# A change to a kernel

A Trainium2 kernel in Tile for eight cores. Each change is traced through the code before it is run; then its result is given, and at the end why.

## The inputs

From the reference program:

~~~python
D_MODEL = 2048
BATCH = 1
SEQ = 256
DEPTH = 1
MLA_HEADS = 8
Q_LORA = 512
KV_LORA = 512
QK_NOPE = 128
QK_ROPE = 64
V_DIM = 128
ROPE_THETA = 10000.0
Q_BLOCK = 128
DIL_HEADS = 8
DIL_DIM = 128
DIL_PATTERNS = ((128, 1), (512, 4), (2048, 16))
DIL_BLOCK = 64
N_BRANCH = 2
D_FF = -(-8 * D_MODEL // (3 * 256)) * 256
RMS_EPS = 1e-6
NEG_INF = -1e30
D_IN = Q_LORA + KV_LORA + QK_ROPE + 3 * DIL_HEADS * DIL_DIM + N_BRANCH * D_MODEL
kernel_name = "hybrid_mla_dilated_gated_encoder"
_drawn_inputs = setup_float32
def setup_float32(seed: int = 0) -> dict:
    key = jax.random.key(0)
    ks = jax.random.split(key, 22)
    def dense(k, fan_in, fan_out):
        return jax.random.normal(k, (DEPTH, fan_in, fan_out), jnp.float32) * fan_in ** -0.5
    def gain(k, n):
        return 1.0 + 0.05 * jax.random.normal(k, (DEPTH, n), jnp.float32)
    return {
        "x": jax.random.normal(ks[0], (BATCH, SEQ, D_MODEL), jnp.float32),
        "g_mix": gain(ks[1], D_MODEL),
        "w_in": dense(ks[2], D_MODEL, D_IN),
        "b_gate": 0.02 * jax.random.normal(ks[3], (DEPTH, N_BRANCH * D_MODEL), jnp.float32),
        "g_cq": gain(ks[4], Q_LORA),
        "w_uq": dense(ks[5], Q_LORA, MLA_HEADS * (QK_NOPE + QK_ROPE)),
        "g_ckv": gain(ks[6], KV_LORA),
        "w_ukv": dense(ks[7], KV_LORA, MLA_HEADS * (QK_NOPE + V_DIM)),
        "g_q_nope": gain(ks[8], QK_NOPE),
        "g_q_rope": gain(ks[9], QK_ROPE),
        "g_k_nope": gain(ks[10], QK_NOPE),
        "g_k_rope": gain(ks[11], QK_ROPE),
        "g_q_dil": gain(ks[12], DIL_DIM),
        "g_k_dil": gain(ks[13], DIL_DIM),
        "w_o_mla": dense(ks[14], MLA_HEADS * V_DIM, D_MODEL),
        "w_o_dil": dense(ks[15], DIL_HEADS * DIL_DIM, D_MODEL),
        "w_o": dense(ks[16], D_MODEL, D_MODEL),
        "g_ffn": gain(ks[17], D_MODEL),
        "w_gate_up": dense(ks[18], D_MODEL, 2 * D_FF),
        "w_down": dense(ks[19], D_FF, D_MODEL),
    }
def setup_float32(seed=0):
    import zlib
    import numpy as np
    out = dict(_drawn_inputs(seed))
    spreads = {}
    factors = {'g_mix': 3.71,
     'b_gate': 8.0,
     'g_cq': 8.0,
     'g_ckv': 8.0,
     'g_q_nope': 8.0,
     'g_q_rope': 8.0,
     'g_k_nope': 8.0,
     'g_k_rope': 8.0,
     'g_q_dil': 8.0,
     'g_k_dil': 8.0,
     'g_ffn': 7.393}
    for name, (base, spread) in spreads.items():
        noise = np.random.default_rng([zlib.crc32(name.encode()), seed]).standard_normal(out[name].shape)
        drawn = base * np.exp(spread * noise) if base else spread * noise
        out[name] = __import__('jax').numpy.asarray(drawn.astype(out[name].dtype))
    for name, factor in factors.items():
        out[name] = (out[name] * factor).astype(out[name].dtype)
    return out
def setup_inputs():
    return {k: jnp.asarray(v).astype(jnp.bfloat16) for k, v in setup_float32(0).items()}
~~~

## The kernel

This version passes the check below.

~~~python
import numpy as np
from concourse import mybir
import concourse.bass as bass
from concourse.libnrt import TRN2_NUM_CORES_PER_NODE
from concourse.replica_groups import get_cc_xor_peer_info
F32 = mybir.dt.float32
F16 = mybir.dt.float16
BF = mybir.dt.bfloat16
ACT = mybir.ActivationFunctionType
ALU = mybir.AluOpType
AX = mybir.AxisListType
EPS = 1e-6
CORES = ("core_a", "core_b", "hbm")
def input_shard_spec():
    col = (None, None, CORES)
    return {
        "w_uq": col,
        "w_ukv": col,
        "w_o_mla": col,
        "w_o_dil": col,
        "w_o": col,
        "w_down": col,
        "g_ffn": (None, CORES),
    }
def _consts():
    inv = (np.float32(10000.0) ** (-np.arange(0, 64, 2, dtype=np.float32) / np.float32(64))).astype(np.float32)
    ang = np.arange(256, dtype=np.float32)[:, None] * inv[None, :]
    cos, sin = np.cos(ang).astype(np.float32), np.sin(ang).astype(np.float32)
    rope = np.concatenate([cos, cos, -sin, sin], axis=1).reshape(2, 128, 128).transpose(1, 0, 2).reshape(128, 256)
    i = np.arange(256)
    d = np.abs(i[:, None] - i[None, :])
    cnt = (d <= 64).astype(np.float64) + (d % 4 == 0) + (d % 16 == 0)
    bias = np.stack([
        np.where(cnt > 0, -(2.0 ** -(h + 1)) * d + np.log(np.maximum(cnt, 1)), -1e30) for h in range(8)
    ]).astype(np.float32)
    return np.eye(128, dtype=np.float16), np.ascontiguousarray(rope), np.ascontiguousarray(bias)
def kernel(tc, ins, outs):
    with tc.manual_schedule(engines={mybir.EngineType.PE, mybir.EngineType.SP, mybir.EngineType.Activation, mybir.EngineType.DVE, mybir.EngineType.Pool}):
        _kernel(tc, ins, outs)
def _kernel(tc, ins, outs):
    nc = tc.nc
    out = outs[0]
    id_np, rope_np, bias_np = _consts()
    id_d = nc.inline_tensor(id_np, name="id_tab")
    rope_d = nc.inline_tensor(rope_np, name="rope_tab")
    bias_d = nc.inline_tensor(bias_np, name="bias_tab")
    PE, V, A, G = nc.tensor, nc.vector, nc.scalar, nc.gpsimd
    with tc.sbuf_pool(name="sb", bufs=1) as sb, tc.psum_pool(name="ps", bufs=1) as pp:
        def ps(bank, shape, dt=F32):
            return pp.tile(shape, dt, name=f"ps{bank}", tag=f"b{bank}")
        SYNC = mybir.DependencyInfo(mybir.DependencyClass.Sync, mybir.DependencyReason.DATA)
        id16 = sb.tile([128, 128], F16, name="id16")
        xt = sb.tile([128, 2, 2048], BF, name="xt", tag="wo")
        xv = ins["x"][0].rearrange("(b p) c -> p b c", p=128)
        nc.sync.dma_start(out=xt[:, 0, :], in_=xv[:, 0, :])
        A.dma_start(out=id16[:], in_=id_d[:, :])
        A.dma_start(out=xt[:, 1, :], in_=xv[:, 1, :])
        vec = sb.tile([16, 128], BF, name="vec")
        vec2 = sb.tile([18, 128], BF, name="vec2")
        rows = lambda n: ins[n][0].rearrange("(a b) -> a b", b=128)
        A.dma_start(out=vec[:], in_=rows("g_mix"))
        pid = nc.sync.partition_id()
        par = V.partition_id() % 2
        own, other = par * 128, (1 - par) * 128
        G.dma_start(out=vec2[0:4, :], in_=rows("g_cq"))
        G.dma_start(out=vec2[4:8, :], in_=rows("g_ckv"))
        for i, n in enumerate(("g_q_dil", "g_k_dil", "g_q_nope", "g_k_nope")):
            G.dma_start(out=vec2[8 + i:9 + i, :], in_=rows(n))
        G.dma_start(out=vec2[12:14, :], in_=rows("g_ffn"))
        grow = sb.tile([1, 128], BF, name="grow")
        G.dma_start(out=grow[:, 0:64], in_=ins["g_q_rope"][0:1, :])
        G.dma_start(out=grow[:, 64:128], in_=ins["g_k_rope"][0:1, :])
        win = ins["w_in"][0].rearrange("(k p) c -> p k c", p=128)
        wc = sb.tile([128, 16, 128], BF, name="wc", tag="wc")
        reg = sb.tile([128, 15360], BF, name="reg")
        wqk = reg[:, 0:4096].rearrange("p (k c) -> p k c", k=8)
        wv = reg[:, 4096:6144].rearrange("p (k c) -> p k c", k=8)
        wg = reg[:, 7168:15360].rearrange("p (k s c) -> p k s c", k=16, s=2)
        wkr = sb.tile([128, 16, 8], BF, name="wkr")
        wuq = sb.tile([128, 4, 192], BF, name="wuq")
        wukv = sb.tile([128, 4, 256], BF, name="wukv")
        bias = sb.tile([128, 2, 256], F32, name="bias", tag="bias")
        rope = sb.tile([128, 2, 128], F32, name="rope")
        wod = sb.tile([128, 8, 256], BF, name="wod")
        woa = sb.tile([128, 8, 256], BF, name="woa", tag="woa")
        xr = sb.tile([128, 2, 256], BF, name="xr")
        wgu0 = sb.tile([128, 16, 2, 320], BF, name="wgu0")
        wgu1 = reg[:, 0:12288].rearrange("p (k s c) -> p k s c", k=16, s=2)
        wdn = sb.tile([128, 8, 5, 256], BF, name="wdn")
        done = []
        W = 4
        def load(out, in_, after=None):
            d = nc.sync.dma_start(out=out, in_=in_)
            if len(done) >= W:
                tc.add_manual_dep(d.ins, done[-W].ins.name, SYNC, reason="queue depth")
            if after is not None:
                tc.add_manual_dep(d.ins, after.ins.name, SYNC, reason="queue order")
            done.append(d)
        def halves(n=2):
            return [slice(h * (16 // n), (h + 1) * (16 // n)) for h in range(n)]
        for ks in halves():
            load(wc[:, ks, :], win[:, ks, bass.ds(pid * 128, 128)])
        bg = ins["b_gate"][0].rearrange("(s c) -> s c", s=2)
        load(vec2[14:18, :], bg[:, bass.ds(pid * 256, 256)].rearrange("s (a b) -> s a b", b=128))
        def load_pair(dst, j, after=None):
            load(dst, win[:, bass.ds(pid % 2 * 8, 8), bass.ds(pid // 2 * 256 + (1088 + 1024 * j), 256)], after)
        def load_g(s):
            for ks in halves():
                load(wg[:, ks, s, :], win[:, ks, bass.ds(pid * 256 + (4160 + 2048 * s), 256)])
        for j in range(2):
            load_pair(wqk[:, :, j * 256:(j + 1) * 256], j)
        load(wkr[:], win[:, :, bass.ds(pid * 8 + 1024, 8)])
        load(wuq[:], ins["w_uq"][0].rearrange("(k p) c -> p k c", p=128))
        load(wukv[:], ins["w_ukv"][0].rearrange("(k p) c -> p k c", p=128))
        qkm = sb.tile([128, 4, 256], F16, name="qkm")
        epsc = sb.tile([128, 1], F32, name="epsc")
        ones = sb.tile([128, 128], F32, name="ones")
        onesb = sb.tile([128, 128], BF, name="onesb")
        warm = sb.tile([128, 512], BF, name="warm")
        V.memset(warm[:], 0.0)
        V.memset(epsc[:], EPS)
        V.memset(ones[:], 1.0)
        V.memset(onesb[:], 1.0)
        V.memset(qkm[:], 0.0)
        A.preload_act_table_set("natural_log_exp_and_others")
        idbf = sb.tile([128, 128], BF, name="idbf")
        call = sb.tile([128, 8, 128], F32, name="call")
        call16 = call[:].bitcast(F16)
        callb = call[:].bitcast(BF)
        cst = sb.tile([128, 8, 18], F32, name="cst")
        stall = sb.tile([128, 8, 2], F32, name="stall")
        oall = [sb.tile([128, 8, 256], BF, name=f"oall{i}") for i in range(2)]
        zall = [sb.tile([128, 8, 256], BF, name=f"zall{i}") for i in range(2)]
        h2 = sb.tile([128, 2, 8, 256], BF, name="h2")
        a5 = sb.tile([128, 8, 256], BF, name="a5")
        o2 = sb.tile([64, 8, 256], BF, name="o2")
        rqk = sb.tile([128, 2, 2, 128], F16, name="rqk")
        rv = sb.tile([128, 2, 128], F16, name="rv")
        h2all = [h2[:, i] for i in range(2)]
        aall = [oall[0][:], oall[1][:], zall[0][:], zall[1][:], callb, a5[0:64]]
        outall = [h2[:, i] for i in range(2)]
        stages = [call, cst, stall, *oall, *zall, h2, a5, o2, rqk, rv]
        with tc.collective(replica_groups=[list(range(8))], shared_outs=[d[:] for d in stages], sems=20) as cc:
            nsem = [0]
            def gather(dst, src):
                sem = cc.sems[nsem[0]]
                nsem[0] += 1
                inc = cc.remote_dma_broadcast_einops(dst, src, remote_sem=sem, repeat="R p f -> S p R f")
                cc.wait_inc(sem, inc, acquire=[dst])
            def swap(dst, src):
                sem = cc.sems[nsem[0]]
                nsem[0] += 1
                for arm in tc.SwitchCoreId([mybir.EngineType.Pool], n=TRN2_NUM_CORES_PER_NODE):
                    peer = get_cc_xor_peer_info(arm.logical, 1, node_id_4=arm.node_id_4)
                    cc.remote_dma(dst, src, remote_sem=sem, pid=peer.peer_pid, routing_id=peer.peer_routing_id, dma_engine_mask=peer.peer_dma_mask)
                cc.wait_inc(sem, 16, acquire=[dst])
            def keep_warm(bank, n):
                p = ps(bank, [128, 512])
                for _ in range(n):
                    PE.matmul(p[:], warm[:, 0:128], warm[:], start=True, stop=True)
            keep_warm(6, 10)
            hT = sb.tile([128, 16, 256], F16, name="hT")
            sx = sb.tile([128, 2, 2], F32, name="sx")
            rx = sb.tile([128, 2], F32, name="rx")
            dg = sb.tile([128, 2, 128], F16, name="dg")
            jka = sb.tile([128, 1024], BF, name="jka", tag="jka")
            jkv = sb.tile([128, 1152], BF, name="jkv", tag="jkv")
            def squares(tb, n):
                A.activation(jka[:, 0:n], xt[:, tb, 0:n], ACT.Square, accum_out=sx[:, tb, 0:1])
                V.scalar_tensor_tensor(jkv[:, 0:2048 - n], xt[:, tb, n:2048], 1.0, xt[:, tb, n:2048], ALU.mult, ALU.mult, accum_out=sx[:, tb, 1:2])
            def diag(tb):
                V.scalar_tensor_tensor(rx[:, tb:tb + 1], sx[:, tb, 0:1], 2048 * EPS, sx[:, tb, 1:2], ALU.add, ALU.add)
                A.activation(rx[:, tb:tb + 1], rx[:, tb:tb + 1], ACT.Ln, scale=1.0 / 2048)
                A.activation(rx[:, tb:tb + 1], rx[:, tb:tb + 1], ACT.Exp, scale=-0.5)
                A.mul(dg[:, tb, :], id16[:], rx[:, tb:tb + 1])
            def turn(tb, q, on_v):
                ts = slice(tb * 128, (tb + 1) * 128)
                p_x = ps(tb * 4 + q, [128, 4, 128])
                for j in range(4):
                    k = q * 4 + j
                    PE.matmul(p_x[:, j, :], xt[:, tb, k * 128:(k + 1) * 128], dg[:, tb, :], start=True, stop=True)
                if on_v:
                    V.tensor_tensor(hT[:, q * 4:q * 4 + 4, ts], p_x[:], gm[:, q * 4:q * 4 + 4].unsqueeze(2).broadcast_to([128, 4, 128]), ALU.mult)
                else:
                    for j in range(4):
                        k = q * 4 + j
                        A.mul(hT[:, k, ts], p_x[:, j, :], gm[:, k:k + 1])
            squares(0, 1024)
            diag(0)
            V.tensor_copy(idbf[:], id16[:])
            p_v = ps(7, [128, 16], BF)
            PE.transpose(p_v[:], vec[:], idbf[0:16, 0:16])
            gm = sb.tile([128, 16], F32, name="gm")
            squares(1, 960)
            V.tensor_copy(gm[:], p_v[:])
            diag(1)
            turn(0, 0, True)
            turn(0, 1, False)
            turn(0, 2, True)
            turn(0, 3, False)
            keep_warm(6, 4)
            turn(1, 0, True)
            turn(1, 1, False)
            turn(1, 2, True)
            turn(1, 3, True)
            def hsta(k, tb):
                return hT[:, k, tb * 128:(tb + 1) * 128]
            p_c = ps(0, [128, 256])
            for k in range(16):
                PE.matmul(p_c[:], wc[:, k, :], hT[:, k, :], start=k == 0, stop=k == 15)
            p_s = ps(1, [128, 18])
            p_v2 = ps(7, [128, 18], BF)
            PE.transpose(p_v2[:], vec2[:], idbf[0:18, 0:18])
            vT = sb.tile([128, 18], F32, name="vT")
            p_gr = ps(6, [128, 128])
            PE.matmul(p_gr[:], onesb[0:1, :], grow[:], start=True, stop=True)
            for tb in range(2):
                for k in range(16):
                    PE.matmul(p_s[:, 2 + 8 * tb:10 + 8 * tb], hsta(k, tb), wkr[:, k, :], start=k == 0, stop=k == 15)
            pay = sb.tile([128, 128], F32, name="pay")
            pay16 = pay[:].bitcast(F16)
            csq = sb.tile([128, 256], BF, name="csq")
            hown = sb.tile([128, 8, 256], F16, name="hown")
            V.tensor_copy(hown[:], hT[:, bass.ds(par * 8, 8), :])
            pay_i = V.tensor_copy(pay16, p_c[:])
            gather(call[:], pay[:])
            A.activation(csq[:], pay16, ACT.Square)
            for tb in range(2):
                PE.matmul(p_s[:, tb:tb + 1], csq[:, tb * 128:(tb + 1) * 128], onesb[:, 0:1], start=True, stop=True)
            pst = sb.tile([128, 18], F32, name="pst")
            pi = V.tensor_copy(pst[:], p_s[:])
            gather(cst[:], pst[:])
            V.tensor_copy(vT[:], p_v2[:])
            gr = sb.tile([128, 2, 64], F32, name="gr")
            A.copy(gr[:], p_gr[:].rearrange("p (a b) -> p a b", a=2))
            hb = sb.tile([128, 4], F32, name="hb")
            V.tensor_scalar(hb[:], vT[:, 14:18], 0.5, None, ALU.mult)
            gg = sb.tile([128, 2], F32, name="gg")
            V.tensor_tensor(gg[:], vT[:, 8:12:2], vT[:, 9:12:2], ALU.mult)
            wuq16 = sb.tile([128, 4, 192], F16, name="wuq16")
            wukv16 = sb.tile([128, 4, 256], F16, name="wukv16")
            def fold(k):
                V.tensor_scalar(wuq16[:, k, 0:64], wuq[:, k, 128:192], vT[:, k:k + 1], None, ALU.mult)
                V.tensor_scalar(wuq16[:, k, 64:192], wuq[:, k, 0:128], vT[:, k:k + 1], None, ALU.mult)
                V.tensor_scalar(wukv16[:, k, :], wukv[:, k, :], vT[:, 4 + k:5 + k], None, ALU.mult)
            fold(0)
            p_qk = [ps(2 + tb, [128, 2, 256]) for tb in range(2)]
            p_vd = ps(0, [128, 2, 256])
            pqk = sb.tile([128, 2, 2, 128], F16, name="pqk")
            pv_ = sb.tile([128, 2, 128], F16, name="pv_")
            def mm_qk(tb):
                for k in range(8):
                    PE.matmul(p_qk[tb][:], hown[:, k, tb * 128:(tb + 1) * 128], wqk[:, k, :].rearrange("p (j c) -> p j c", j=2), start=k == 0, stop=k == 7)
            mm_qk(0)
            for k in range(1, 4):
                fold(k)
            mm_qk(1)
            load(rope[:], rope_d[:, :].rearrange("p (b f) -> p b f", b=2), pay_i)
            load_pair(wv[:], 2, pi)
            load_g(0)
            load(bias[:], bias_d[bass.ds(pid, 1), :, :].rearrange("o (b p) f -> p (o b) f", p=128))
            load_g(1)
            load(wod[:], ins["w_o_dil"][0].rearrange("(k p) c -> p k c", p=128))
            load(woa[:], ins["w_o_mla"][0].rearrange("(k p) c -> p k c", p=128))
            ropeg = sb.tile([128, 4, 128], F32, name="ropeg")
            for i in range(2):
                for lo, hi, g0 in ((0, 64, 0), (64, 96, 32), (96, 128, 0)):
                    G.tensor_tensor(ropeg[:, 2 * i:2 * i + 2, lo:hi], rope[:, :, lo:hi], gr[:, i:i + 1, g0:g0 + hi - lo].broadcast_to([128, 2, hi - lo]), ALU.mult)
            p_m = [ps(4 + tb, [128, 448]) for tb in range(2)]
            for tb in range(2):
                for k in range(4):
                    PE.matmul(p_m[tb][:, 0:192], call16[:, k, tb * 128:(tb + 1) * 128], wuq16[:, k, :], start=k == 0, stop=k == 3)
                for k in range(4):
                    PE.matmul(p_m[tb][:, 192:448], call16[:, 4 + k, tb * 128:(tb + 1) * 128], wukv16[:, k, :], start=k == 0, stop=k == 3)
            for tb in range(2):
                for k in range(8):
                    PE.matmul(p_vd[:, tb, :], hown[:, k, tb * 128:(tb + 1) * 128], wv[:, k, :], start=k == 0, stop=k == 7)
            ms = sb.tile([128, 10], F32, name="ms")
            rm = sb.tile([128, 10], F32, name="rm")
            rn = sb.tile([128, 4, 64], F32, name="rn")
            t1 = sb.tile([128, 4, 64], F32, name="ro1")
            t2 = sb.tile([128, 4, 64], F32, name="ro2")
            vm = sb.tile([128, 2, 128], BF, name="vm")
            sqr = sb.tile([128, 2, 64], F32, name="sqr")
            mc = sb.tile([128, 2, 2], F32, name="mc")
            sqm = sb.tile([128, 2, 320], F32, name="sqm", tag="jka")
            kr = cst[:, :, 2:18].rearrange("p r (b j) -> p b r j", b=2)
            def rope_mix(i):
                ii = slice(i, i + 2)
                V.tensor_tensor(t1[:, ii], rn[:, ii], ropeg[:, ii, 0:64], ALU.mult)
                V.tensor_tensor(t2[:, ii, 0:32], rn[:, ii, 32:64], ropeg[:, ii, 64:96], ALU.mult)
                V.tensor_tensor(t2[:, ii, 32:64], rn[:, ii, 0:32], ropeg[:, ii, 96:128], ALU.mult)
                V.tensor_tensor(qkm[:, ii, 128:192], t1[:, ii], t2[:, ii], ALU.add)
            for tb in range(2):
                A.activation(sqr[:, tb, :].rearrange("p (r j) -> p r j", r=8), kr[:, tb], ACT.Square, scale=64.0 ** -0.5)
            V.tensor_reduce(mc[:], cst[:, :, 0:2].rearrange("p (g r) b -> p g b r", g=2), AX.X, ALU.add)
            V.tensor_reduce(ms[:, 8:10], sqr[:], AX.X, ALU.add)
            A.activation(rm[:, 8:10], ms[:, 8:10], ACT.Ln, bias=epsc[:])
            A.activation(rm[:, 8:10], rm[:, 8:10], ACT.Exp, scale=-0.5)
            mc2 = sb.tile([128, 2, 2], F32, name="mc2")
            V.tensor_scalar(mc2[:], mc[:], 1.0 / 512, EPS, ALU.mult, ALU.add)
            eq = sb.tile([128, 2, 3], F32, name="eq")
            for i, g in enumerate((1, 0, 0)):
                V.tensor_scalar(eq[:, :, i], mc2[:, g, :], EPS, None, ALU.mult)
            V.tensor_copy(ms[:, 6:8], mc2[:, 1, :])
            def m_squares(tb):
                A.activation(sqm[:, tb, 64:320], p_m[tb][:, 64:320], ACT.Square, scale=128.0 ** -0.5)
                A.activation(sqm[:, tb, 0:64], p_m[tb][:, 0:64], ACT.Square, scale=64.0 ** -0.5)
            def m_sums(tb):
                V.tensor_reduce(ms[:, 3 * tb + 1:3 * tb + 3], sqm[:, tb, 64:320].rearrange("p (a b) -> p a b", a=2), AX.X, ALU.add)
                V.tensor_reduce(ms[:, 3 * tb:3 * tb + 1], sqm[:, tb, 0:64], AX.X, ALU.add)
            for tb in range(2):
                V.tensor_copy(pqk[:, tb], p_qk[tb][:, :, bass.ds(other, 128)])
            swap(rqk[:], pqk[:])
            gpid = G.partition_id()
            G.tensor_copy(xr[:], xt[:, :, bass.ds(gpid * 256, 256)])
            m_squares(0)
            for tb in range(2):
                V.tensor_scalar(rn[:, 2 + tb, :].rearrange("p (r j) -> p r j", r=8), kr[:, tb], rm[:, 8 + tb:9 + tb], None, ALU.mult)
            rope_mix(2)
            m_sums(0)
            m_squares(1)
            qkd = sb.tile([128, 2, 2, 128], F16, name="qkd")
            kd = sb.tile([128, 2, 128], F16, name="kd")
            vd = sb.tile([128, 2, 128], BF, name="vd")
            md = sb.tile([128, 2, 2], F32, name="md")
            rd = sb.tile([128, 2, 2], F32, name="rd")
            sqd = sb.tile([128, 2, 2, 128], F32, name="sqd", tag="wc")
            rqs = sb.tile([128, 2], F32, name="rqs")
            for tb in range(2):
                V.tensor_tensor(qkd[:, tb], p_qk[tb][:, :, bass.ds(own, 128)], rqk[:, tb], ALU.add)
            V.tensor_copy(pv_[:], p_vd[:, :, bass.ds(other, 128)])
            swap(rv[:], pv_[:])
            for j in (1, 0):
                for tb in range(2):
                    A.activation(sqd[:, tb, j, :], qkd[:, tb, j, :], ACT.Square, scale=128.0 ** -0.5, accum_out=md[:, j, tb:tb + 1])
            A.activation(rd[:], md[:], ACT.Ln, bias=epsc[:])
            A.activation(rd[:], rd[:], ACT.Exp, scale=-0.5)
            m_sums(1)
            msv = ms[:, 0:6].rearrange("p (b i) -> p b i", b=2)
            V.tensor_tensor(msv[:, :, 0:2], msv[:, :, 0:2], eq[:, :, 1:3], ALU.add)
            V.tensor_tensor(ms[:, 2:6:3], ms[:, 2:6:3], eq[:, :, 0], ALU.add)
            A.activation(rm[:, 0:8], ms[:, 0:8], ACT.Ln)
            A.activation(rm[:, 0:8], rm[:, 0:8], ACT.Exp, scale=-0.5)
            for tb in range(2):
                V.tensor_scalar(kd[:, tb, :], qkd[:, tb, 1, :], rd[:, 1, tb:tb + 1], None, ALU.mult)
            V.tensor_scalar(rqs[:], rd[:, 0, :], 128.0 ** -0.5, None, ALU.mult)
            V.tensor_scalar(qkm[:, 0, 0:128], p_m[0][:, 64:192], rm[:, 1:2], None, ALU.mult)
            A.mul(qkm[:, 1, 0:128], p_m[1][:, 64:192], rm[:, 4:5])
            for tb in range(2):
                V.tensor_scalar(rn[:, tb, :], p_m[tb][:, 0:64], rm[:, 3 * tb:3 * tb + 1], None, ALU.mult)
            for tb in range(2):
                A.mul(qkm[:, 2 + tb, 0:128], p_m[tb][:, 192:320], rm[:, 2 + 3 * tb:3 + 3 * tb])
            rope_mix(0)
            for tb in range(2):
                A.mul(vm[:, tb, :], p_m[tb][:, 320:448], rm[:, 6 + tb:7 + tb])
            gt = sb.tile([128, 2, 2, 256], F32, name="gt")
            gorder = [(0, 0), (0, 1), (1, 0), (1, 1)]
            p_gt = {}
            def gate(i, lo, hi):
                s, ct = gorder[i]
                if lo == 0:
                    p_gt[i] = ps((1, 0, 2)[i], [128, 256])
                for k in range(lo, hi):
                    PE.matmul(p_gt[i][:], wg[:, k, s, ct * 128:(ct + 1) * 128], hT[:, k, :], start=k == 0, stop=k == 15)
            def gate_out(i, func):
                s, ct = gorder[i]
                A.activation(gt[:, s, ct, :], p_gt[i][:], func, scale=0.5, bias=hb[:, 2 * s + ct:2 * s + ct + 1])
            p_mt = [ps(7, [128, 2, 256], F16), ps(6, [128, 2, 256], F16)]
            def mtr(i, h):
                for tb in range(2):
                    PE.transpose(p_mt[h][:, i, tb * 128:(tb + 1) * 128], qkm[:, 2 * i + tb, h * 128:(h + 1) * 128], id16[:])
            mT = sb.tile([128, 2, 2, 256], F16, name="mT")
            prm = sb.tile([128, 2, 256], F16, name="prm")
            prd = sb.tile([128, 2, 256], F16, name="prd")
            td = sb.tile([128, 2, 256], F32, name="td", tag="jkv")
            sm = sb.tile([128, 4, 4], F32, name="sm")
            scm = 192.0 ** -0.5
            gate(0, 0, 8)
            p_dt = ps(2, [128, 2, 256], F16)
            for tb in range(2):
                PE.transpose(p_dt[:, 0, tb * 128:(tb + 1) * 128], qkd[:, tb, 0, :], id16[:])
            for tb in range(2):
                PE.transpose(p_dt[:, 1, tb * 128:(tb + 1) * 128], kd[:, tb, :], id16[:])
            dT = sb.tile([128, 2, 256], F16, name="dT")
            V.tensor_scalar(dT[:, 0, :], p_dt[:, 0, :], gg[:, 0:1], None, ALU.mult)
            V.tensor_copy(dT[:, 1, :], p_dt[:, 1, :])
            V.tensor_tensor(vd[:], p_vd[:, :, bass.ds(own, 128)], rv[:], ALU.add)
            gate(0, 8, 16)
            p_sd = ps(3, [128, 2, 256])
            for qb in range(2):
                PE.matmul(p_sd[:, qb, :], dT[:, 0, qb * 128:(qb + 1) * 128], dT[:, 1, :], start=True, stop=True)
            mtr(0, 0)
            mtr(1, 0)
            mtr(0, 1)
            mtr(1, 1)
            A.mul(mT[:, 0, 0, :], p_mt[0][:, 0, :], gg[:, 1:2])
            A.copy(mT[:, 0, 1, :], p_mt[0][:, 1, :])
            for qb in range(2):
                V.scalar_tensor_tensor(td[:, qb, :], p_sd[:, qb, :], rqs[:, qb:qb + 1], bias[:, qb, :], ALU.mult, ALU.add)
                V.tensor_reduce(sm[:, 1, 2 + qb:3 + qb], td[:, qb, :], AX.X, ALU.max, negate=True)
                if qb == 0:
                    V.tensor_copy(mT[:, 1, :, :], p_mt[1][:])
                A.activation(prd[:, qb, :], td[:, qb, :], ACT.Exp, bias=sm[:, 1, 2 + qb:3 + qb], accum_out=sm[:, 2, 2 + qb:3 + qb])
            gate(1, 0, 8)
            p_ms = [ps(4 + qb, [128, 256]) for qb in range(2)]
            for qb in range(2):
                for h in range(2):
                    PE.matmul(p_ms[qb][:], mT[:, h, 0, qb * 128:(qb + 1) * 128], mT[:, h, 1, :], start=h == 0, stop=h == 1)
            V.reciprocal(sm[:, 3, 2:4], sm[:, 2, 2:4])
            for qb in range(2):
                V.tensor_scalar(prd[:, qb, :], prd[:, qb, :], sm[:, 3, 2 + qb:3 + qb], None, ALU.mult)
            for qb in range(2):
                V.tensor_reduce(sm[:, 0, qb:qb + 1], p_ms[qb][:], AX.X, ALU.max)
                V.tensor_scalar(sm[:, 1, qb:qb + 1], sm[:, 0, qb:qb + 1], -scm, None, ALU.mult)
                A.activation(prm[:, qb, :], p_ms[qb][:], ACT.Exp, bias=sm[:, 1, qb:qb + 1], scale=scm, accum_out=sm[:, 2, qb:qb + 1])
            def ptr(pr, banks, name, eng):
                pT = sb.tile([128, 2, 256], F16, name=f"pT_{name}")
                for kb in range(2):
                    p_pt = ps(banks[kb], [128, 256], F16)
                    for qb in range(2):
                        PE.transpose(p_pt[:, qb * 128:(qb + 1) * 128], pr[:, qb, kb * 128:(kb + 1) * 128], id16[:])
                    if eng == "a":
                        A.copy(pT[:, kb, :], p_pt[:])
                    else:
                        V.tensor_copy(pT[:, kb, :], p_pt[:])
                return pT
            def pv(pT, v, bank, dst, eng):
                p_o = ps(bank, [128, 256])
                for kb in range(2):
                    PE.matmul(p_o[:], v[:, kb, :], pT[:, kb, :], start=kb == 0, stop=kb == 1)
                return A.copy(dst, p_o[:]) if eng == "a" else V.tensor_copy(dst, p_o[:])
            oa = sb.tile([128, 256], BF, name="oa")
            ob = sb.tile([128, 256], BF, name="ob")
            gate(1, 8, 12)
            pTd = ptr(prd, (3, 7), "d", "v")
            gate(1, 12, 16)
            obi = pv(pTd, vd, 6, ob[:], "a")
            gather(oall[1][:], ob[:])
            V.reciprocal(sm[:, 3, 0:2], sm[:, 2, 0:2])
            for qb in range(2):
                V.tensor_scalar(prm[:, qb, :], prm[:, qb, :], sm[:, 3, qb:qb + 1], None, ALU.mult)
            A.preload_act_table_set("exp_and_others")
            gate(2, 0, 8)
            pTm = ptr(prm, (4, 5), "m", "v")
            gate(2, 8, 12)
            oai = pv(pTm, vm, 7, oa[:], "v")
            gather(oall[0][:], oa[:])
            gate_out(0, ACT.Tanh)
            gate_out(1, ACT.Tanh)
            gate(2, 12, 16)
            gate_out(2, ACT.Tanh)
            p_xr = ps(3, [128, 2, 256], BF)
            for ct in range(2):
                for tb in range(2):
                    PE.transpose(p_xr[:, ct, tb * 128:(tb + 1) * 128], xr[:, tb, ct * 128:(ct + 1) * 128], idbf[:])
            xT = sb.tile([128, 2, 256], F32, name="xT")
            A.copy(xT[:], p_xr[:])
            wo = sb.tile([128, 16, 256], BF, name="wo", tag="wo")
            wo_d = ins["w_o"][0].rearrange("(k p) c -> p k c", p=128)
            for ks in halves():
                load(wo[:, ks, :], wo_d[:, ks, :])
            wgu_d = ins["w_gate_up"][0].rearrange("(k p) c -> p k c", p=128)
            CH = [slice(4 * c, 4 * c + 4) for c in range(4)]
            def load_gu0(c, after):
                for s in range(2):
                    load(wgu0[:, CH[c], s, :], wgu_d[:, CH[c], bass.ds(pid * 704 + 5632 * s, 320)], after)
            def load_gu1(c, after):
                for s in range(2):
                    load(wgu1[:, CH[c], s, :], wgu_d[:, CH[c], bass.ds(pid * 704 + (320 + 5632 * s), 384)], after)
            T = [slice(0, 128), slice(128, 256)]
            xTg = sb.tile([128, 2, 256], F32, name="xTg")
            gfh = sb.tile([128, 2], F32, name="gfh")
            V.tensor_scalar(gfh[:], vT[:, 12:14], 0.5, None, ALU.mult)
            for ct in range(2):
                V.tensor_scalar(xTg[:, ct, :], xT[:, ct, :], vT[:, 12 + ct:13 + ct], None, ALU.mult)
            zi = {}
            def gate3(tb):
                p = ps(tb, [128, 256])
                for k in range(16):
                    PE.matmul(p[:, T[tb]], wg[:, k, 1, 128:256], hT[:, k, T[tb]], start=k == 0, stop=k == 15)
                A.activation(gt[:, 1, 1, T[tb]], p[:, T[tb]], ACT.Tanh, scale=0.5, bias=hb[:, 3:4])
            def y_z(tb):
                zz = {}
                for s in (1, 0):
                    w = (woa, wod)[s]
                    p = ps(4 + 2 * s + tb, [128, 2, 128])
                    for ct in range(2):
                        for h in range(8):
                            PE.matmul(p[:, ct, :], w[:, h, ct * 128:(ct + 1) * 128], oall[s][:, h, T[tb]], start=h == 0, stop=h == 7)
                    zz[s] = sb.tile([128, 2, 128], F32, name=f"zz{s}{tb}", tag="tmp", bufs=6)
                    V.scalar_tensor_tensor(zz[s][:], gt[:, s, :, T[tb]], 1.0, p[:], ALU.add, ALU.mult)
                z = sb.tile([128, 2, 128], BF, name=f"z{tb}")
                zi[tb] = V.tensor_tensor(z[:], zz[0][:], zz[1][:], ALU.add)
                gather(zall[tb][:], z[:].rearrange("p c t -> p (c t)"))
            load_gu0(0, None)
            load_gu0(1, obi)
            load_gu0(2, oai)
            gate3(0)
            y_z(0)
            load_gu0(3, zi[0])
            gate3(1)
            y_z(1)
            x1 = sb.tile([128, 2, 256], F32, name="x1", tag="bias")
            x1q = sb.tile([128, 2, 256], BF, name="x1q", tag="jkv")
            p_st = ps(1, [128, 2])
            p_w = [ps(2 + tb, [128, 2, 128]) for tb in range(2)]
            hgi = {}
            def w_o(tb):
                for ct in range(2):
                    for k in range(16):
                        PE.matmul(p_w[tb][:, ct, :], wo[:, k, ct * 128:(ct + 1) * 128], zall[tb][:, k // 2, T[k % 2]], start=k == 0, stop=k == 15)
                hg = sb.tile([128, 2, 128], BF, name=f"hg{tb}")
                for ct in range(2):
                    hgi[tb] = V.scalar_tensor_tensor(hg[:, ct, :], p_w[tb][:, ct, :], gfh[:, ct:ct + 1], xTg[:, ct, T[tb]], ALU.mult, ALU.add)
                gather(h2all[tb], hg[:].rearrange("p c t -> p (c t)"))
            w_o(0)
            load_gu1(0, zi[1])
            load_gu1(1, hgi[0])
            w_o(1)
            load_gu1(2, hgi[1])
            load_gu1(3, hgi[1])
            for tb in range(2):
                V.scalar_tensor_tensor(x1[:, :, T[tb]], p_w[tb][:], 0.5, xT[:, :, T[tb]], ALU.mult, ALU.add)
                A.activation(x1q[:, :, T[tb]], x1[:, :, T[tb]], ACT.Square)
            st = sb.tile([128, 2], F32, name="st")
            def stats():
                for tb in range(2):
                    for ct in range(2):
                        PE.matmul(p_st[:, tb:tb + 1], x1q[:, ct, T[tb]], onesb[:, 0:1], start=ct == 0, stop=ct == 1)
                V.tensor_copy(st[:], p_st[:])
                gather(stall[:], st[:])
            def gu_mm(p, w, c, tb=None):
                for k in range(4 * c, 4 * c + 4):
                    if tb is None:
                        PE.matmul(p[:].rearrange("p (b t) -> p b t", b=2), w(k), h2[:, :, k // 2, T[k % 2]], start=k == 0, stop=k == 15)
                    else:
                        PE.matmul(p[:, T[tb]], w(k), h2[:, tb, k // 2, T[k % 2]], start=k == 0 and tb == 0, stop=False)
            def w0(i, s):
                return lambda k: wgu0[:, k, s, i * 128:(i + 1) * 128]
            def w1(i, s):
                return lambda k: wgu1[:, k, s, i * 128:(i + 1) * 128]
            pt = [ps(b, [128, 256]) for b in (4, 5, 6, 7)]
            def first(c, tb=None):
                for j in (0, 2, 1, 3):
                    gu_mm(pt[j], w0(j // 2, j % 2), c, tb)
            first(0, 0)
            first(1, 0)
            stats()
            first(0, 1)
            first(1, 1)
            first(2)
            first(3)
            ss = sb.tile([128, 2], F32, name="ss")
            V.tensor_reduce(ss[:], stall[:].rearrange("p r b -> p b r"), AX.X, ALU.add)
            ss2 = sb.tile([128, 2], F32, name="ss2")
            V.tensor_scalar(ss2[:], ss[:], 1.0 / 2048, EPS, ALU.mult, ALU.add)
            rs = sb.tile([128, 2], F32, name="rs")
            seed = sb.tile([128, 2], mybir.dt.int32, name="seed")
            y2 = sb.tile([128, 2], F32, name="y2")
            V.tensor_scalar(seed[:], ss2[:].bitcast(mybir.dt.int32), 1, None, ALU.arith_shift_right)
            V.tensor_scalar(rs[:].bitcast(mybir.dt.int32), seed[:], -1, 0x5F3759DF, ALU.mult, ALU.add)
            for _ in range(4):
                V.tensor_tensor(y2[:], rs[:], rs[:], ALU.mult)
                V.scalar_tensor_tensor(y2[:], ss2[:], -0.5, y2[:], ALU.mult, ALU.mult)
                V.scalar_tensor_tensor(rs[:], y2[:], 1.5, rs[:], ALU.add, ALU.mult)
            rb = sb.tile([128, 2, 2, 128], BF, name="rb")
            for tb in range(2):
                V.tensor_scalar(rb[:, 0, tb, :], ones[:], rs[:, tb:tb + 1], None, ALU.mult)
                V.scalar_tensor_tensor(rb[:, 1, tb, :], ones[:], rs[:, tb:tb + 1], rb[:, 0, tb, :], ALU.mult, ALU.subtract)
            wdn2 = sb.tile([128, 4, 256], BF, name="wdn2", tag="wc")
            wgu5 = sb.tile([128, 16, 128], BF, name="wgu5", tag="woa")
            for h in range(4):
                for s in range(2):
                    G.tensor_copy(wgu5[:, h * 4:(h + 1) * 4, s * 64:(s + 1) * 64], wgu0[:, h * 4:(h + 1) * 4, s, 256:320])
            FF = [0, 128, 320, 448, 576]
            wdn_d = ins["w_down"][0].rearrange("(r f) c -> f r c", r=8)
            for i in (0, 1, 5, 2, 3, 4):
                if i < 5:
                    load(wdn[:, :, i, :], wdn_d[FF[i]:FF[i] + 128])
                else:
                    for e in range(2):
                        load(wdn2[64 * e:64 * e + 64], wdn_d[256:320, e::2])
            def act_piece(i, gp, up, n):
                vv = sb.tile([128, 256], F32, name=f"vv{i}", tag="tmp", bufs=6)
                th = sb.tile([128, 256], F32, name=f"th{i}", tag="tmp", bufs=6)
                uu = sb.tile([128, 256], F32, name=f"uu{i}", tag="tmp", bufs=6)
                ac = sb.tile([n, 256], BF, name=f"ac{i}")
                V.tensor_tensor(vv[0:n, :], gp, R[0:n, :], ALU.mult)
                A.activation(th[0:n, :], vv[0:n, :], ACT.Tanh, scale=0.5)
                V.tensor_tensor(uu[0:n, :], up, R[0:n, :] if n == 128 else R[64:128, :], ALU.mult)
                V.scalar_tensor_tensor(th[0:n, :], th[0:n, :], 1.0, vv[0:n, :], ALU.add, ALU.mult)
                V.tensor_tensor(ac[:], th[0:n, :], uu[0:n, :], ALU.mult)
                gather(aall[i], ac[:])
            pm = ps(3, [128, 256])
            for c in range(4):
                gu_mm(pm, lambda k: wgu5[:, k, :], c)
            p_R = ps(1, [128, 256])
            for tb in range(2):
                for j in range(2):
                    PE.matmul(p_R[:, tb * 128:(tb + 1) * 128], rb[:, j, tb, :], idbf[:], start=j == 0, stop=j == 1)
            R = sb.tile([128, 256], F32, name="R")
            A.copy(R[:], p_R[:])
            for i in range(2):
                act_piece(i, pt[2 * i][:], pt[2 * i + 1][:], 128)
            act_piece(5, pm[0:64, :], pm[64:128, :], 64)
            pt = [ps(b, [128, 256]) for b in (0, 1, 2, 4, 5, 6)]
            for c in range(4):
                for j in range(6):
                    gu_mm(pt[j], w1(j // 2, j % 2), c)
            for i in range(3):
                act_piece(2 + i, pt[2 * i][:], pt[2 * i + 1][:], 128)
            G.tensor_copy(a5[64:128, 0::2, :], a5[0:64, 1::2, :])
            SEG = [(0, 128), (128, 64), (192, 64)]
            DB = [(7, 3), (0, 1), (2, 4)]
            p_d = {}
            def down(g, pieces):
                t0, n = SEG[g]
                for i in pieces:
                    w, a = (wdn[:, :, i, :], aall[i]) if i < 5 else (wdn2[:], a5[:, 0::2, :])
                    for ct in range(2):
                        if i == 0:
                            p_d[g, ct] = ps(DB[g][ct], [128, n])
                        last = 4 if i == 5 else 8
                        for r in range(last):
                            PE.matmul(p_d[g, ct][:], w[:, r, ct * 128:(ct + 1) * 128], a[:, r, t0:t0 + n], start=i == 0 and r == 0, stop=i == 4 and r == 7)
            foT = {}
            def add_x(g):
                t0, n = SEG[g]
                foT[g] = sb.tile([128, 2, n], BF, name=f"foT{g}")
                for ct in range(2):
                    V.scalar_tensor_tensor(foT[g][:, ct, :], p_d[g, ct][:], 0.5, x1[:, ct, t0:t0 + n], ALU.mult, ALU.add)
            def emit(g, dst, parts):
                t0, n = SEG[g]
                p = ps((5, 6, 5)[g], [n, 256], BF)
                for ct in range(2):
                    PE.transpose(p[:, ct * 128:(ct + 1) * 128], foT[g][:, ct, :], idbf[:])
                fo = sb.tile([n, 256], BF, name=f"fo{g}")
                V.tensor_copy(fo[:], p[:])
                gather(dst, fo[:])
                m = n // parts
                for i in range(parts):
                    (nc.sync if i % 2 == 0 else A).dma_start(out=out[0, t0 + i * m:t0 + (i + 1) * m, :], in_=dst[i * m:(i + 1) * m].rearrange("p r f -> p (r f)"))
            for g in range(3):
                down(g, (0, 1))
            for g in range(3):
                down(g, (5,))
            down(0, (2,))
            down(1, (2,))
            down(0, (3, 4))
            add_x(0)
            down(1, (3,))
            emit(0, h2[:, 0], 1)
            down(1, (4,))
            add_x(1)
            down(2, (2,))
            emit(1, h2[0:64, 1], 1)
            down(2, (3, 4))
            add_x(2)
            emit(2, o2[:], 2)
~~~

## The check

Each version is built for the chip and then run in the instruction-level simulator with its race detector on. The run must end, and the outputs must be finite and agree with the reference within bounds. A version can fail by a data race, a semaphore race, a deadlock, NaN or inf, wrong values, a read of memory that it has not written, or a refusal by the build. The simulator fills memory that was never written with NaN and refuses most reads of bytes that still belong to an earlier tile. Tile gives a tile its slot at its first write; tiles of one tag take their slots in the order in which the code first writes them, while other ready work may be reordered; a deadlock over slots is found when the kernel is built. The race detector takes semaphore waits and drains, with what follows from them, as order. Queue order serves between TensorE's matmuls and transposes, except in the row-tile case below; on another engine it does not order a compute instruction's write after an earlier compute instruction's read, whatever the distance. It also counts as data races, when nothing orders them, two engines on one PSUM bank and 32-partition quadrant, reads included; two matmuls from different row tiles of one tiling mode into one bank and quadrant; and two Pool instructions in which different Q7 cores both read or both write the same 16 partitions, the cores being counted from each operand's start partition. A wait on an engine's compute instruction covers its earlier compute instructions. Most reads of SBUF or PSUM bytes last written under another tensor's name are refused, padding included.

## Change 1, to the kernel above

~~~diff
--- before.py
+++ after.py
@@ -104,9 +104,8 @@
         load(vec2[14:18, :], bg[:, bass.ds(pid * 256, 256)].rearrange("s (a b) -> s a b", b=128))
         def load_pair(dst, j, after=None):
             load(dst, win[:, bass.ds(pid % 2 * 8, 8), bass.ds(pid // 2 * 256 + (1088 + 1024 * j), 256)], after)
-        def load_g(s):
-            for ks in halves():
-                load(wg[:, ks, s, :], win[:, ks, bass.ds(pid * 256 + (4160 + 2048 * s), 256)])
+        def load_g(s, h, after=None):
+            load(wg[:, halves()[h], s, :], win[:, halves()[h], bass.ds(pid * 256 + (4160 + 2048 * s), 256)], after)
         for j in range(2):
             load_pair(wqk[:, :, j * 256:(j + 1) * 256], j)
         load(wkr[:], win[:, :, bass.ds(pid * 8 + 1024, 8)])
@@ -257,11 +256,7 @@
             mm_qk(1)
             load(rope[:], rope_d[:, :].rearrange("p (b f) -> p b f", b=2), pay_i)
             load_pair(wv[:], 2, pi)
-            load_g(0)
-            load(bias[:], bias_d[bass.ds(pid, 1), :, :].rearrange("o (b p) f -> p (o b) f", p=128))
-            load_g(1)
-            load(wod[:], ins["w_o_dil"][0].rearrange("(k p) c -> p k c", p=128))
-            load(woa[:], ins["w_o_mla"][0].rearrange("(k p) c -> p k c", p=128))
+            load_g(0, 0)
             ropeg = sb.tile([128, 4, 128], F32, name="ropeg")
             for i in range(2):
                 for lo, hi, g0 in ((0, 64, 0), (64, 96, 32), (96, 128, 0)):
@@ -310,8 +305,14 @@
                 V.tensor_reduce(ms[:, 3 * tb + 1:3 * tb + 3], sqm[:, tb, 64:320].rearrange("p (a b) -> p a b", a=2), AX.X, ALU.add)
                 V.tensor_reduce(ms[:, 3 * tb:3 * tb + 1], sqm[:, tb, 0:64], AX.X, ALU.add)
             for tb in range(2):
-                V.tensor_copy(pqk[:, tb], p_qk[tb][:, :, bass.ds(other, 128)])
+                pqi = V.tensor_copy(pqk[:, tb], p_qk[tb][:, :, bass.ds(other, 128)])
             swap(rqk[:], pqk[:])
+            load_g(0, 1, pqi)
+            load(bias[:], bias_d[bass.ds(pid, 1), :, :].rearrange("o (b p) f -> p (o b) f", p=128))
+            load_g(1, 0)
+            load_g(1, 1)
+            load(wod[:], ins["w_o_dil"][0].rearrange("(k p) c -> p k c", p=128))
+            load(woa[:], ins["w_o_mla"][0].rearrange("(k p) c -> p k c", p=128))
             gpid = G.partition_id()
             G.tensor_copy(xr[:], xt[:, :, bass.ds(gpid * 256, 256)])
             m_squares(0)
@@ -320,6 +321,12 @@
             rope_mix(2)
             m_sums(0)
             m_squares(1)
+            m_sums(1)
+            msv = ms[:, 0:6].rearrange("p (b i) -> p b i", b=2)
+            V.tensor_tensor(msv[:, :, 0:2], msv[:, :, 0:2], eq[:, :, 1:3], ALU.add)
+            V.tensor_tensor(ms[:, 2:6:3], ms[:, 2:6:3], eq[:, :, 0], ALU.add)
+            A.activation(rm[:, 0:8], ms[:, 0:8], ACT.Ln)
+            A.activation(rm[:, 0:8], rm[:, 0:8], ACT.Exp, scale=-0.5)
             qkd = sb.tile([128, 2, 2, 128], F16, name="qkd")
             kd = sb.tile([128, 2, 128], F16, name="kd")
             vd = sb.tile([128, 2, 128], BF, name="vd")
@@ -327,33 +334,31 @@
             rd = sb.tile([128, 2, 2], F32, name="rd")
             sqd = sb.tile([128, 2, 2, 128], F32, name="sqd", tag="wc")
             rqs = sb.tile([128, 2], F32, name="rqs")
+            def d_stats(j):
+                for tb in range(2):
+                    A.activation(sqd[:, tb, j, :], qkd[:, tb, j, :], ACT.Square, scale=128.0 ** -0.5, accum_out=md[:, j, tb:tb + 1])
+                A.activation(rd[:, j, :], md[:, j, :], ACT.Ln, bias=epsc[:])
+                A.activation(rd[:, j, :], rd[:, j, :], ACT.Exp, scale=-0.5)
             for tb in range(2):
                 V.tensor_tensor(qkd[:, tb], p_qk[tb][:, :, bass.ds(own, 128)], rqk[:, tb], ALU.add)
+            d_stats(1)
+            V.tensor_scalar(qkm[:, 0, 0:128], p_m[0][:, 64:192], rm[:, 1:2], None, ALU.mult)
+            A.mul(qkm[:, 1, 0:128], p_m[1][:, 64:192], rm[:, 4:5])
+            for tb in range(2):
+                V.tensor_scalar(rn[:, tb, :], p_m[tb][:, 0:64], rm[:, 3 * tb:3 * tb + 1], None, ALU.mult)
+            for tb in range(2):
+                A.mul(qkm[:, 2 + tb, 0:128], p_m[tb][:, 192:320], rm[:, 2 + 3 * tb:3 + 3 * tb])
+            for tb in range(2):
+                V.tensor_scalar(kd[:, tb, :], qkd[:, tb, 1, :], rd[:, 1, tb:tb + 1], None, ALU.mult)
             V.tensor_copy(pv_[:], p_vd[:, :, bass.ds(other, 128)])
             swap(rv[:], pv_[:])
-            for j in (1, 0):
-                for tb in range(2):
-                    A.activation(sqd[:, tb, j, :], qkd[:, tb, j, :], ACT.Square, scale=128.0 ** -0.5, accum_out=md[:, j, tb:tb + 1])
-            A.activation(rd[:], md[:], ACT.Ln, bias=epsc[:])
-            A.activation(rd[:], rd[:], ACT.Exp, scale=-0.5)
-            m_sums(1)
-            msv = ms[:, 0:6].rearrange("p (b i) -> p b i", b=2)
-            V.tensor_tensor(msv[:, :, 0:2], msv[:, :, 0:2], eq[:, :, 1:3], ALU.add)
-            V.tensor_tensor(ms[:, 2:6:3], ms[:, 2:6:3], eq[:, :, 0], ALU.add)
-            A.activation(rm[:, 0:8], ms[:, 0:8], ACT.Ln)
-            A.activation(rm[:, 0:8], rm[:, 0:8], ACT.Exp, scale=-0.5)
-            for tb in range(2):
-                V.tensor_scalar(kd[:, tb, :], qkd[:, tb, 1, :], rd[:, 1, tb:tb + 1], None, ALU.mult)
-            V.tensor_scalar(rqs[:], rd[:, 0, :], 128.0 ** -0.5, None, ALU.mult)
-            V.tensor_scalar(qkm[:, 0, 0:128], p_m[0][:, 64:192], rm[:, 1:2], None, ALU.mult)
-            A.mul(qkm[:, 1, 0:128], p_m[1][:, 64:192], rm[:, 4:5])
-            for tb in range(2):
-                V.tensor_scalar(rn[:, tb, :], p_m[tb][:, 0:64], rm[:, 3 * tb:3 * tb + 1], None, ALU.mult)
-            for tb in range(2):
-                A.mul(qkm[:, 2 + tb, 0:128], p_m[tb][:, 192:320], rm[:, 2 + 3 * tb:3 + 3 * tb])
+            vown = sb.tile([128, 2, 128], F16, name="vown")
+            V.tensor_copy(vown[:], p_vd[:, :, bass.ds(own, 128)])
+            G.tensor_tensor(vd[:], vown[:], rv[:], ALU.add)
             rope_mix(0)
             for tb in range(2):
                 A.mul(vm[:, tb, :], p_m[tb][:, 320:448], rm[:, 6 + tb:7 + tb])
+            d_stats(0)
             gt = sb.tile([128, 2, 2, 256], F32, name="gt")
             gorder = [(0, 0), (0, 1), (1, 0), (1, 1)]
             p_gt = {}
@@ -385,15 +390,15 @@
             dT = sb.tile([128, 2, 256], F16, name="dT")
             V.tensor_scalar(dT[:, 0, :], p_dt[:, 0, :], gg[:, 0:1], None, ALU.mult)
             V.tensor_copy(dT[:, 1, :], p_dt[:, 1, :])
-            V.tensor_tensor(vd[:], p_vd[:, :, bass.ds(own, 128)], rv[:], ALU.add)
+            V.tensor_scalar(rqs[:], rd[:, 0, :], 128.0 ** -0.5, None, ALU.mult)
             gate(0, 8, 16)
-            p_sd = ps(3, [128, 2, 256])
-            for qb in range(2):
-                PE.matmul(p_sd[:, qb, :], dT[:, 0, qb * 128:(qb + 1) * 128], dT[:, 1, :], start=True, stop=True)
             mtr(0, 0)
             mtr(1, 0)
             mtr(0, 1)
             mtr(1, 1)
+            p_sd = ps(3, [128, 2, 256])
+            for qb in range(2):
+                PE.matmul(p_sd[:, qb, :], dT[:, 0, qb * 128:(qb + 1) * 128], dT[:, 1, :], start=True, stop=True)
             A.mul(mT[:, 0, 0, :], p_mt[0][:, 0, :], gg[:, 1:2])
             A.copy(mT[:, 0, 1, :], p_mt[0][:, 1, :])
             for qb in range(2):
@@ -407,13 +412,15 @@
             for qb in range(2):
                 for h in range(2):
                     PE.matmul(p_ms[qb][:], mT[:, h, 0, qb * 128:(qb + 1) * 128], mT[:, h, 1, :], start=h == 0, stop=h == 1)
+            def m_softmax(qb):
+                V.tensor_reduce(sm[:, 0, qb:qb + 1], p_ms[qb][:], AX.X, ALU.max)
+                V.tensor_scalar(sm[:, 1, qb:qb + 1], sm[:, 0, qb:qb + 1], -scm, None, ALU.mult)
+                A.activation(prm[:, qb, :], p_ms[qb][:], ACT.Exp, bias=sm[:, 1, qb:qb + 1], scale=scm, accum_out=sm[:, 2, qb:qb + 1])
+            m_softmax(0)
             V.reciprocal(sm[:, 3, 2:4], sm[:, 2, 2:4])
             for qb in range(2):
                 V.tensor_scalar(prd[:, qb, :], prd[:, qb, :], sm[:, 3, 2 + qb:3 + qb], None, ALU.mult)
-            for qb in range(2):
-                V.tensor_reduce(sm[:, 0, qb:qb + 1], p_ms[qb][:], AX.X, ALU.max)
-                V.tensor_scalar(sm[:, 1, qb:qb + 1], sm[:, 0, qb:qb + 1], -scm, None, ALU.mult)
-                A.activation(prm[:, qb, :], p_ms[qb][:], ACT.Exp, bias=sm[:, 1, qb:qb + 1], scale=scm, accum_out=sm[:, 2, qb:qb + 1])
+            m_softmax(1)
             def ptr(pr, banks, name, eng):
                 pT = sb.tile([128, 2, 256], F16, name=f"pT_{name}")
                 for kb in range(2):
@@ -432,16 +439,16 @@
                 return A.copy(dst, p_o[:]) if eng == "a" else V.tensor_copy(dst, p_o[:])
             oa = sb.tile([128, 256], BF, name="oa")
             ob = sb.tile([128, 256], BF, name="ob")
-            gate(1, 8, 12)
+            gate(1, 8, 16)
+            gate(2, 0, 4)
             pTd = ptr(prd, (3, 7), "d", "v")
-            gate(1, 12, 16)
+            gate(2, 4, 8)
             obi = pv(pTd, vd, 6, ob[:], "a")
             gather(oall[1][:], ob[:])
             V.reciprocal(sm[:, 3, 0:2], sm[:, 2, 0:2])
             for qb in range(2):
                 V.tensor_scalar(prm[:, qb, :], prm[:, qb, :], sm[:, 3, qb:qb + 1], None, ALU.mult)
             A.preload_act_table_set("exp_and_others")
-            gate(2, 0, 8)
             pTm = ptr(prm, (4, 5), "m", "v")
             gate(2, 8, 12)
             oai = pv(pTm, vm, 7, oa[:], "v")
@@ -493,8 +500,8 @@
                 z = sb.tile([128, 2, 128], BF, name=f"z{tb}")
                 zi[tb] = V.tensor_tensor(z[:], zz[0][:], zz[1][:], ALU.add)
                 gather(zall[tb][:], z[:].rearrange("p c t -> p (c t)"))
-            load_gu0(0, None)
-            load_gu0(1, obi)
+            load_gu0(0, obi)
+            load_gu0(1, oai)
             load_gu0(2, oai)
             gate3(0)
             y_z(0)
~~~

### Trace

**Step 1. The diff, hunk by hunk.**
1. `load_g(s, h, after=None)` now issues one half of one `s` per call. It touches `wg`, a view of `reg`.
2. After `load_pair(wv[:], 2, pi)` only `load_g(0, 0)` remains. The loads of `bias`, `wod`, `woa` and the other `wg` halves leave.
3. `pqi` names the last `pqk` copy. After `swap(rqk[:], pqk[:])` come `load_g(0, 1, pqi)`, `bias`, `load_g(1, 0)`, `load_g(1, 1)`, `wod`, `woa`.
4. `m_sums(1)`, the `msv` adds and Ln/Exp of `rm[:, 0:8]` move ahead of `qkd`.
5. `d_stats(j)` splits the `md`/`rd` work. `qkm`, `rn` and `kd` move up. New tile `vown` is added; `vd` is now added on Pool. `d_stats(0)` follows `vm`.
6. `rqs` moves to just before `gate(0, 8, 16)`. `p_sd` (bank 3) moves behind the four `mtr` calls.
7. `m_softmax(qb)`: half 0 runs before the reciprocal, half 1 after the `prd` scaling.
8. Gates 1 and 2 are interleaved differently with `ptr` and `pv` (banks 0 and 2).
9. `load_gu0(0, obi)` and `load_gu0(1, oai)`.

**Step 2. Do the four `wg` loads still cover everything?** `halves()` gives slices 0:8 and 8:16. The calls are (0,0), (0,1), (1,0), (1,1), so k = 0..15 for both `s`, each with columns `pid * 256 + (4160 + 2048 * s)`, as before. Gates 0 and 1 use s = 0, gate 2 and `gate3` use s = 1, and all are written later in the code than the four loads. Coverage is whole.

**Step 3. Can SP stall for ever on `pqi`?** `pqi` is a DVE copy out of `p_qk[1]`. That bank needs `hown` and `wqk`; DVE work in front of it needs `wuq`, `wukv`, `cst` and ACT results. Those loads stand earlier on SP. PE ahead of it also runs `p_m`, and `p_vd` with `wv`; `wv` is loaded before `pqi` is named. Pool's `ropeg` needs `rope`, likewise earlier. None of `wg`, `bias`, `wod`, `woa` is needed before `pqi`. Each load still waits on `done[-4]`, always an older load. No cycle arises here.

**Step 4. The later waits, `obi` and `oai`.** SP order there is two `wo` halves, then `load_gu0(0, obi)`, `load_gu0(1, oai)`, `load_gu0(2, oai)`. `obi` needs `prd`, `vd`, `dT` and gate parts, whose loads are all older on SP. `oai` needs `prm` and `vm`, likewise. The `wo` slot needs the readers of `xt` to finish; the last is `G.tensor_copy(xr[:], ...)`, which follows `swap(rqk)` on Pool. That swap needs only `pqk` on both cores. `wgu0` is first read by `first(0, 0)`, after all these. It ends without a loop.

**Step 5. Statistics order.** `m_sums(1)` writes `ms` 4:6 and 3:4 from `sqm[:, 1]`, which `m_squares(1)` has just written. The `msv` adds read `eq`, written earlier. `ms[:, 6:8]` comes from `mc2`. So `rm[:, 0:8]` has all eight inputs written. `rm[:, 8:10]` is not touched. Readers of `rm` at columns 0..7 all stand later.

**Step 6. Is a half of `rd` read before it exists?** `d_stats(1)` writes `md[:, 1, :]` and `rd[:, 1, :]`; `kd` reads only `rd[:, 1, tb]`. `d_stats(0)` stands after `vm`, and `V.tensor_scalar(rqs[:], rd[:, 0, :], ...)` is written after it. `rqs` is first read in `td`, further down. `sqd` still takes its `wc` slot between `wc` and `wdn2`; `wc` is last read for `p_c`. Ln and Exp in `d_stats(0)` precede `A.preload_act_table_set("exp_and_others")`, so the active set has both. Every read has its writer.

**Step 7. The Pool add.** `G.tensor_tensor(vd[:], vown[:], rv[:], ALU.add)` has SBUF operands only, [128, 2, 128] each; the Trainium skill's PSUM page bars Pool from PSUM, and `vown` is the copy that avoids it. F16 inputs with BF output are converted in an elementwise op; nothing accumulates. Who writes `rv`? `swap(rv[:], pv_[:])` with `cc.wait_inc(sem, 16, acquire=[dst])` stands before the add and names `rv` as acquired. `vown` is written by DVE, a tracked dependency across engines. The GPSIMD page warns that neighbouring Pool instructions are no barrier between Q7 cores; here all three operands start at partition 0, so core k reads and writes only its 16 partitions. No other Pool instruction touches `vd`, `vown` or `rv`, apart from the exchange and its wait.

Could Pool block its own peer? The send of `pv_` goes out ahead of the add on each core, and `pv_` needs `kd`, which needs `rqk`, which needs only the first swap. Both cores advance.

**Step 8. Rounding of `vown`.** Half of the sum is rounded to F16 before the add. The other half, `rv`, already came in F16, and the result is rounded to BF. With `g_mix` near 3.7, values are a few units, far from F16 overflow. The loss is below that of BF.

**Step 9. PSUM banks.** Bank 0: `p_vd` is read by `pv_` and `vown`, both DVE, before gate 1 first writes the bank. Bank 2: `p_qk[0]`, `p_dt`, then gate 2, whose first matmul now precedes `ptr`; `p_dt` was read into `dT` well before. Bank 3: `p_qk[1]`, `p_sd`, `p_pt`; the order of first writes is kept. Banks 7 and 6: `p_mt` is written by `mtr`, then read; `ptr` in 7 and `pv` in 6 follow. Banks 4 and 5: DVE and ACT both read `p_m[0]` and `p_m[1]`; accesses of two engines within one such tile are serialized by the tracker. In `m_softmax` the Exp waits on `sm`, which follows the reduce of the same bank.

Gate 1 covers 0:8 and 8:16; gate 2 covers 0:4, 4:8, 8:12, 12:16. Each has one start at k = 0 and one stop at 15, alone in its bank, so no `first_mm` clears another open group.

**Step 10. `p_sd` and `m_softmax`.** `p_sd` reads `dT`, already written. The reciprocal of `sm[:, 2, 2:4]` reads sums of both `prd` Exps, which stand earlier on ACT than the Exp of `m_softmax(0)`. `prm` halves are both done before the later reciprocal of `sm[:, 2, 0:2]`. The softmax values are unchanged.

**Step 11. Space.** `vown` adds 512 bytes per partition. Running total: weights, `reg`, inputs and tables up to `wdn` come to 101120; through `rv` 144288; through `vd` and the small statistics 177504; with `vown` 178016; through `ob` 190368; with `xT`, `xTg`, six `tmp` slots, `z`, `hg`, `rb`, `ac`, `R`, `foT`, `fo` about 210560. The SBUF page gives about 208 KiB, 212992 bytes, leaving about 2.4 KiB. It fits, though not by much.

**Step 12. Semaphores.** `cc.sems`: 18 gathers and 2 swaps make 20, in the same order on all cores.

**Step 13. Weighing.** No fault was followed to an end. The riskiest new access is Pool's read of `rv`; the line that closes it is `cc.wait_inc(sem, 16, acquire=[dst])`. The remaining doubt lies in the space margin and in how Pool's add is ordered after the acquire. The forecast is a pass.

Verdict before the run: it passes the check (chance of passing: 86 in 100).

### Result

The version passed the check.

## Why change 1 passed

A near version deadlocked:

~~~text
concourse.bass_interp.DeadlockException: Deadlock detected!
Tile ps0_819 (needed by I-820, InstMatmult from kernel.py::367) is waiting for a slot of tag 'b0' of pool 'ps' (bufs=1); all of that tag's slots are held by ps0_350.
If the tiles on a line above must be live at the same time, raise bufs= for their tag or give some of them another tag.
Core 0, ins I-821, InstMatmult from kernel.py::367 deadlocked waiting for instruction I-820, InstMatmult from kernel.py::367 to start in instruction I-821
Core 0, ins I-822, InstMatmult from kernel.py::367 deadlocked waiting for instruction I-821, InstMatmult from kernel.py::367 to start in instruction I-822
[cut]
~~~

From that version to this one:

~~~diff
--- before.py
+++ after.py
@@ -353,4 +353,7 @@
             V.tensor_copy(pv_[:], p_vd[:, :, bass.ds(other, 128)])
             swap(rv[:], pv_[:])
+            vown = sb.tile([128, 2, 128], F16, name="vown")
+            V.tensor_copy(vown[:], p_vd[:, :, bass.ds(own, 128)])
+            G.tensor_tensor(vd[:], vown[:], rv[:], ALU.add)
             rope_mix(0)
             for tb in range(2):
@@ -419,5 +422,4 @@
                 V.tensor_scalar(prd[:, qb, :], prd[:, qb, :], sm[:, 3, 2 + qb:3 + qb], None, ALU.mult)
             m_softmax(1)
-            V.tensor_tensor(vd[:], p_vd[:, :, bass.ds(own, 128)], rv[:], ALU.add)
             def ptr(pr, banks, name, eng):
                 pT = sb.tile([128, 2, 256], F16, name=f"pT_{name}")
~~~

The riskiest place is bank 0. `p_vd = ps(0, [128, 2, 256])` and gate 1, through `ps((1, 0, 2)[i], [128, 256])`, share tag b0 with `bufs=1`, so the last read of `p_vd` must not depend on anything that comes after `gate(1, 0, 8)` on PE.

This version reads it twice on DVE, into `pv_` and by `V.tensor_copy(vown[:], p_vd[:, :, bass.ds(own, 128)])`, before that gate. The Pool add then needs only `vown` and `rv`, both in SBUF.

The near version read `p_vd` in the `vd` add after `m_softmax(1)`. That softmax needs `p_ms`, whose matmuls follow `gate(1, 0, 8)` on PE. The gate therefore waits for the slot, the slot for the DVE add, and the add, in queue order, for the gate.

The message agrees: `ps0_819`, needed by a matmul, waits for tag b0, held by `ps0_350`. It does not name the Python variables, but the near version's hunk begins at line 353 with the `pv_` copy, which makes line 367 the matmul in `gate`; only gate 1 uses tag b0, and the tile before it on that tag is `p_vd`. The deciding rule, that a slot is freed only after its tile's last access, here a read, fits the code's `bufs=1` and the message.

In the kernel before the change, the `vd` add stood before `gate(1, 0, 8)`.

On a chip. No chip run of this version is shown, and a pass in the simulator leaves that open.

The trace in hindsight. The forecast was right. Step 9 decided it: "`p_vd` is read by `pv_` and `vown`, both DVE, before gate 1 first writes the bank". It states the order but does not spell out the slot cycle that a later read would close.

Step 7 is false where it says "`pv_` needs `kd`": the copy reads only `p_vd`; `kd` merely stands ahead of it on DVE. Its conclusion is unaffected. It also counts the wait among the Pool instructions; `cc.wait_inc` as written here executes nothing on Pool and makes this core's later accesses of `rv` wait for the count.

Step 11's totals recount to 210560 bytes and a margin of about 2,300; step 12's 18 gathers and 2 swaps are right.

The pass settles both doubts of step 13, space and the read of `rv`: the wait declared with `acquire=[dst]` holds the add itself.

To carry over. When a PSUM read is moved, or a matmul into the same one-slot tag is moved, check that the old tile's last reader does not sit behind work that needs matmuls queued after the new tile's first write.
